# A change to a kernel

A Trainium2 kernel in raw Bass. Each change is traced through the code before it is run; then its result is given, and at the end why.

## The inputs

From the reference program:

~~~python
D_MODEL = 1024
BATCH = 1
SEQ = 256
DEPTH = 2
N_A_LAYERS = DEPTH // 2
N_B_LAYERS = DEPTH - N_A_LAYERS
A_CHUNK = 128
A_GROUPS = 8
A_WIDTH = 2 * D_MODEL
A_GROUP_DIM = A_WIDTH // A_GROUPS
B_HEADS = 16
B_HEAD_DIM = D_MODEL // B_HEADS
B_BLOCK = 256
B_TOPK = 3
B_QCHUNK = 32
N_EXPERTS = 64
TOP_K = 8
N_GROUPS = 8
TOPK_GROUPS = 4
EXPERT_DIM = 256
SHARED_DIM = 256
ROUTED_SCALE = 2.5
MOE_ROW_BLOCK = 128
RMS_EPS = 1e-6
LN_EPS = 1e-5
NEG_INF = -1e30
POOL_GROUPS = 4
POOL_GROUP_DIM = 128
POOL_WIDTH = POOL_GROUPS * POOL_GROUP_DIM
POOL_WINDOWS = (2, 4, 8, 16)
LRU_HEADS = 10
LRU_HEAD_DIM = 128
LRU_WIDTH = LRU_HEADS * LRU_HEAD_DIM
CONV_WIDTH = 4
LRU_C = 8.0
D_FF = 2816
EPS = 1e-6
IN_WIDTH = POOL_WIDTH + 2 * LRU_WIDTH + 2 * D_MODEL
_drawn_inputs = setup_inputs
def setup_inputs(seed=0):
    out = dict(first_inputs(seed))
    for name, value in second_inputs(seed + 1).items():
        if name != "x":
            out[name + "_2"] = value
    return out
def setup_inputs(seed=0):
    import zlib
    import numpy as np
    out = dict(_drawn_inputs(seed))
    spreads = {}
    factors = {'norm_mix': 8.0,
     'norm_ffn': 2.809,
     'a_b_in': 8.0,
     'a_ln_g': 8.0,
     'a_ln_b': 8.0,
     'a_b_s': 8.0,
     'kv_norm': 8.0,
     'kv_ada_b': 8.0,
     'norm_ffn1_2': 4.689,
     'norm_mix_2': 3.841,
     'pool_b_2': 54.765,
     'conv_b_2': 3.251,
     'lru_b_a_2': 48.228,
     'lru_b_x_2': 24.067,
     'norm_ffn2_2': 5.632,
     'final_norm_2': 8.777}
    for name, (base, spread) in spreads.items():
        noise = np.random.default_rng([zlib.crc32(name.encode()), seed]).standard_normal(out[name].shape)
        drawn = base * np.exp(spread * noise) if base else spread * noise
        out[name] = __import__('jax').numpy.asarray(drawn.astype(out[name].dtype))
    for name, factor in factors.items():
        out[name] = (out[name] * factor).astype(out[name].dtype)
    return out
~~~

## The kernel

This version passes the check below. Parts that the changes do not touch are left out, as marked.

~~~python
import math
from contextlib import ExitStack
import concourse.bass as bass
from concourse import mybir
F32 = mybir.dt.float32
F32R = mybir.dt.float32r
U32 = mybir.dt.uint32
I32 = mybir.dt.int32
ALU = mybir.AluOpType
ACT = mybir.ActivationFunctionType
AX = mybir.AxisListType
P = 128
D = 1024
K = D // P
S = 256
# ... lines 16 to 30 left out
OVER = 38
# ... lines 32 to 46 left out
GROUPS_PER_TURN = 4
# ... lines 48 to 71 left out
def moe_units():
    quarters = {"T": 4, "M": 2, "L": 1, "O": 1}
    places = {"T": list(range(TOPS)), "M": list(range(TOPS, TOPS + MIDS)), "L": list(range(TOPS + MIDS, E))}
    over = list(range(OVER))
# ... lines 76 to 80 left out
    for kind in kinds:
        unit, at = [], 0
        for c in kind:
            width = quarters[c] * QUARTER
            if c == "O":
                unit.append(("over", over.pop(0), at, width))
# ... lines 87 to 90 left out
        assert at == P
        units.append(tuple(unit))
    assert not over and not any(places.values())
    return units, order
MOE, PLACE_OF = moe_units()
NP = len(MOE)
BATCHES = NP // 2
OVER_PAIR = {blk[1]: p for p, unit in enumerate(MOE) for blk in unit if blk[0] == "over"}
# ... lines 99 to 104 left out
assert len(GRANULES) % BASE_RING == 0
# ... lines 106 to 119 left out
def m_order(m):
    seq = ["rank", "turnr", "index", "g0_3", "prefix", "turnw", "over", "S0"]
# ... lines 122 to 129 left out
class Books:
    def __init__(self):
        self.n = {}
        self.at = {}
    def book(self, what, key, count=1):
        self.at[what, key] = self.n.get(what, 0)
        self.n[what] = self.at[what, key] + count
    def own(self, bk, key, count=1):
        self.book(bk, key, count)
        self.book("own" + bk, key, count)
    def pair(self, key, count, own=True):
        book = self.own if own else self.book
        book("G", key, (count + 1) // 2)
        book("U", key, count // 2)
    def norm(self, n):
        for bk in "GUBM":
            if n not in GAINED_NORMS:
                self.own(bk, "norm_" + NORMS[n])
            elif bk in "BM":
                self.book(bk, "norm_" + NORMS[n])
    def row(self, key):
        for bk in "MB":
            self.own(bk, "row_" + key)
    def swiglu(self, key, groups):
        self.book("unit", key, 3 * groups)
        self.book("down", key, groups)
# ... lines 156 to 162 stand in the diff
    before = [who for i in sorted(SCALED_BY) if i < n for who in SCALED_BY[i]]
    return sum(by in who for who in before + list(SCALED_BY[n][:t + 1]))
def qkv_bank(f):
    return ("Y", 0) if f == 0 else (pair_bank(f), f // 2 - (f % 2 == 0))
def gate_bank(hd):
    return "UG"[hd % 2]
def book_all():
    b = Books()
    b.norm(0)
    b.book("Y", "ada_first")
    b.book("B", "gm_in1")
    b.own("B", "ws")
    b.own("M", "ws")
    b.book("unit", "gm", GM_UNITS)
    b.book("down", "gm", CHUNK_GROUPS)
    b.book("half", "gm", 3)
# ... lines 179 to 182 left out
    for m in range(2):
        b.norm(1 + 2 * m)
        key = f"moe{m}"
# ... lines 186 to 188 left out
        for f, bk in enumerate("UGB"):
# ... lines 190 to 192 left out
        b.book("G", key + "pairs", NP)
        for p in range(NP):
            if p // 2 + 1 < BATCHES:
                b.own("U", f"{key}g{p // 2 + 1}_{2 * (p % 2) + 1}")
            b.own("U", f"{key}down{p}")
        b.own("B", key + "pairs", NP)
        b.book("half", key, 3)
        if m == 0:
            b.norm(2)
            b.book("half", "at", 3)
            b.book("unit", "at", 16)
            b.book("down", "at", 4)
            for bk, count in (("Y", 1), ("G", 5), ("U", 6)):
                b.book(bk, "qkv", count)
            b.book("M", "ada_at", 2)
            b.book("B", "ada_at")
            for bk, count in (("G", PAIRS), ("U", PAIRS), ("B", PAIRS // 2), ("M", PAIRS // 2)):
                b.own(bk, "heads", count)
            b.row("at")
    for l in range(LAYERS):
        b.norm(5 + 3 * l)
        b.swiglu(f"ffn1_{l}", FF_UNITS)
        b.book("half", f"ffn1_{l}", 3)
        b.norm(6 + 3 * l)
        b.book("unit", f"mix_{l}", IN_UNITS + 8 + POOL_UNITS + LRU_UNITS + 4)
        b.book("down", f"mix_{l}", 2 + 5 + 4)
        b.pair(f"in_{l}", IN_FIRST, own=False)
        b.book("B", f"in1_{l}")
        for bk in "MB":
            b.own(bk, f"pool_{l}")
        b.pair(f"gates_{l}", LH)
        for f in range(IN_FIRST, IN_UNITS):
            b.book(pair_bank(f), f"in_{l}_{f}")
        b.book("Y", f"gl_{l}")
        b.book("half", f"lru_{l}", 3)
        b.book("half", f"mix_{l}", 3)
        for bk in "GUBM":
            b.book(bk, f"gp_{l}")
            b.book(bk, f"yp_{l}")
        for bk in "GUBM":
            b.book("own" + bk, f"turned_{l}")
            b.book(bk, f"turned_{l}", 0)
        b.norm(7 + 3 * l)
        b.swiglu(f"ffn2_{l}", FF_UNITS)
        b.book("half", f"ffn2_{l}", 3)
    return b
def swiglu_order(groups):
    order = [("gate", 0), ("up", 0)]
    for n in range(1, groups):
        order += [("gate", n), ("up", n), ("down", n - 1)]
    return order + [("down", groups - 1)]
# ... lines 244 to 252 left out
def build(nc, A, out):
    b = book_all()
    with ExitStack() as ctx:
        place = {}
        def sb(name, shape, dt=F32):
            t = ctx.enter_context(nc.sbuf_tensor(name, shape, dt))
            place[name] = nc.sbuf_base - 4 * math.prod(shape[1:])
            return t
        def over(name, home, at, shape, dt=F32):
            return nc.alloc_sbuf_tensor_at(name, shape, dt, offset=place[home] + 4 * at)
        def sem(name):
            return ctx.enter_context(nc.semaphore(name))
        ring = sb("ring", [P, RING, UNIT])
        part_hi = sb("part_hi", [P, SPLIT, UNIT], F32R)
# ... lines 267 to 272 stand in the diff
        h = sb("h", [P, K, S])
        arena = sb("arena", [P, 16448])
        ident = sb("ident", [P, P])
        ones = sb("ones", [P, P])
        mask = sb("mask", [P, KEYS])
        diag = sb("diag", [P, TT, P])
        swi = sb("swi", [P, 4, S])
        silu, hidden = swi[:, 0:2, :], swi[:, 2:4, :]
# ... lines 281 to 285 left out
        before = sb("before", [P, P])
# ... lines 287 to 295 left out
        gated_select = [diag, over("gated_select1", "turned_rank", 0, [P, TT, P])]
# ... lines 297 to 316 left out
        bank = {
            "Y": ctx.enter_context(nc.psum_tensor("Y", [P, TT, D], F32)),
            "G": ctx.enter_context(nc.psum_tensor("G", [P, 2, S], F32)),
            "U": ctx.enter_context(nc.psum_tensor("U", [P, 2, S], F32)),
            "B": ctx.enter_context(nc.psum_tensor("B", [P, 2, S], F32)),
            "M": ctx.enter_context(nc.psum_tensor("M", [P, 2, S], F32)),
# ... lines 323 to 339 left out
        bv_parts = [over("bv_hi", "arena", 6400, [CHUNK_GROUPS, W], F32R), over("bv_lo", "arena", 6656, [CHUNK_GROUPS, W], F32R)]
        bs = wt[0:CHUNK_GROUPS, 0:P]
        bs_parts = [over("bs_hi", "turned_rank", 0, [CHUNK_GROUPS, P], F32R), over("bs_lo", "turned_rank", P, [CHUNK_GROUPS, P], F32R)]
        unit_row = over("unit_row", "arena", 14336, [CHUNK_GROUPS, CHUNK_GROUPS, P], F32R)
        group_hi = over("group_hi", "arena", 10240, [P, 2, TT, W], F32R)
        group_lo = over("group_lo", "arena", 11264, [P, 2, TT, W], F32R)
        wst_parts = [over("wst_hi", "arena", 13312, [P, CHUNK_GROUPS, P], F32R), over("wst_lo", "h", 0, [P, CHUNK_GROUPS, P], F32R)]
# ... lines 347 to 435 left out
        def turned_chunk(n, k):
            if n not in GAINED_NORMS:
                return bank["GUBM"[k // 2]][:, k % 2, :]
            if k % 4 < 2:
                return bank["BM"[k % 4]][:, k // 4, :]
# ... lines 441 to 452 left out
        unit_done = sem("unit_done")
# ... lines 454 to 463 left out
        rows_ready = sem("rows_ready")
# ... lines 465 to 477 left out
        drained = {n: sem("drained" + n) for n in "YGUBM"}
# ... lines 479 to 506 left out
        xr_round = sem("xr_round")
        xr_ready = sem("xr_ready")
        select_ready = sem("select_ready")
        gated_ready = sem("gated_ready")
        base_in = [sem(f"base_in{i}") for i in range(BASE_RING)]
        over_wide_in = [sem(f"over_wide_in{i}") for i in range(OVER_WIDES)]
        over_down_in = [sem(f"over_down_in{i}") for i in range(2)]
# ... lines 514 to 519 stand in the diff
        h_round = sem("h_round")
        shared_first = sem("shared_first")
        gv_ready = sem("gv_ready")
        bias_round = sem("bias_round")
        bias_ready = sem("bias_ready")
        group_round = sem("group_round")
        group_ready = sem("group_ready")
# ... lines 527 to 546 left out
        def arrival(n, turn=0):
            at = order.index(("unit", n)) if n < GM_UNITS else n + RINGED
            return at % RING, turn * (16 * PER_TURN // RING) + 16 * (at // RING + 1)
        def wait_done(eng, n, turn=0):
            eng.wait_ge(unit_done, turn * PER_TURN + (n + 1))
        def wait_full(eng, bk, key, i=0):
# ... lines 553 to 555 left out
        def wait_drained(eng, bk, key, i=0):
            eng.wait_ge(drained[bk], i + (b.at[bk, key] + 1))
        def wait_pair_drained(eng, key, f):
            wait_drained(eng, pair_bank(f), key, f // 2)
        def wait_free(eng, bk, key, i=0):
            n = i + b.at[bk, key]
            if not (isinstance(n, int) and n == 0):
                eng.wait_ge(drained[bk], n)
# ... lines 564 to 580 left out
        for at, name in ((2, "norm_ffn"), (5, "norm_ffn1_2"), (7, "norm_mix_2"), (9, "norm_ffn2_2")):
# ... lines 582 to 602 left out
        def view_a(unit):
            return unit.rearrange("p (k n) -> p k n", k=K)
# ... lines 605 to 607 left out
        def _(eng):
# ... lines 609 to 626 left out
            def wait_eaten(m, g):
# ... lines 628 to 632 left out
                else:
                    wait_full(eng, "B", f"moe{m}pairs", p)
# ... lines 635 to 655 left out
            def load(src, wide, n=None, turn=0):
# ... lines 657 to 667 left out
                eng.dma_start(view_a(dst) if wide == K else view_b(dst), src).then_inc(landed[slot], 16)
# ... lines 669 to 697 left out
            for m in range(2):
# ... lines 699 to 717 left out
                def load_granule(g):
# ... lines 719 to 722 left out
                    place = PLACE_OF[e]
# ... lines 724 to 781 left out
        def _(eng):
# ... lines 783 to 825 left out
            for m in range(LAYERS):
# ... lines 827 to 836 left out
                def load_over_down(j):
                    if j >= 2:
                        wait_full(eng, "B", f"moe{m}pairs", OVER_PAIR[j - 2])
# ... lines 840 to 855 left out
        def _(eng):
            rounded, squared = [0], [0]
            def next_hi(count=1, turn=0):
                for _ in range(count):
                    n = rounded[0]
                    rounded[0] += 1
                    if n >= b.n["unit"]:
                        continue
                    slot, landing = arrival(n, turn)
                    eng.wait_ge(landed[slot], landing)
                    if n >= SPLIT:
                        eng.wait_ge(unit_done, turn * PER_TURN + (n - SPLIT + 1))
                    eng.activation(part_hi[:, n % SPLIT, :], ring[:, slot, :], ACT.Copy).then_inc(hi_ready, 1)
# ... lines 869 to 899 left out
            def gained_out(n, gain):
                i = GAINED_NORMS.index(n)
                for k in range(K):
# ... lines 903 to 906 left out
                    eng.activation(h_hi[:, k, :], turned_chunk(n, k), ACT.Identity, scale=gain[:, k:k + 1]).then_inc(out_round, 1)
            def chunks_out(n, hi, gain, shift):
                use = 0 if n == 0 else 1
                for k in range(K):
# ... lines 911 to 922 left out
                    eng.activation(hi[:, k, :], h_out[:, k, :], ACT.Copy).then_inc(chunk_round, 1)
            def vec(v):
                return ada[:, v * K:(v + 1) * K]
            def experts(m):
# ... lines 927 to 935 left out
                def y_round_out(p):
                    for half, bk in enumerate("UB"):
                        wait_full(eng, "U", f"{key}down{p}") if half == 0 else wait_full(eng, "B", key + "pairs", p)
# ... lines 939 to 944 left out
                for p in range(NP):
# ... lines 946 to 955 left out
                    if m == 1 and p == ROW_PAIRS[1] + 1:
                        eng.dma_start(final_row, A["final_norm"].partition_broadcast(P)).then_inc(final_in, 16)
                    eng.activation(swi[:, p % 2, :], bank["G"][:, 0, :], ACT.Silu).then_inc(silu_ready, 1)
                    if nb < BATCHES:
                        gather_out(nb, f)
                        gather_out(nb, f + 1, "U")
# ... lines 962 to 977 stand in the diff
            def swiglu(key, groups):
                turns = (groups - 2) // GROUPS_PER_TURN
                silu_group(key, 0)
                silu_group(key, 1)
                with eng.Fori(0, turns) as i:
                    for g in range(GROUPS_PER_TURN):
                        silu_group(key, 2 + g, i)
                rounded[0] += (turns - 1) * PER_TURN
                for n in range(2 + turns * GROUPS_PER_TURN, groups):
# ... lines 987 to 990 left out
            eng.activation(cact[:], cvec[:], ACT.Silu).then_inc(cact_ready, 1)
# ... lines 992 to 1000 left out
            next_hi()
            eng.wait_ge(coef_ready, 1)
            chunks_out(0, h_hi, coef[:, 0], vec(0))
            next_hi(SPLIT - 1)
# ... lines 1005 to 1011 left out
            for f in range(16):
                bk = "B" if f == 1 else pair_bank(f)
                wait_done(eng, b.at["unit", "gm"] + f)
                if f == 0:
                    for t, half_bk in enumerate("GU"):
                        eng.activation(vtok[:, t, 0:W], bank[half_bk][:, 0, :], ACT.Gelu_apprx_tanh).then_inc(drained[half_bk], 1)
                elif f < 8:
# ... lines 1019 to 1034 left out
                next_hi()
            for g in range(CHUNK_GROUPS - 1):
                if g + 2 < CHUNK_GROUPS:
                    group_out(g + 2)
                next_hi()
            for m in range(2):
                norm_squares(1 + 2 * m)
                eng.wait_ge(coef_ready, 2 + 3 * m)
                for q, bk in enumerate("GU"):
# ... lines 1044 to 1049 left out
                for q, bk in enumerate("GUBM"):
                    wait_drained(eng, bk, "norm_" + NORMS[1 + 2 * m])
                    part = slice(2 * q, 2 * q + 2)
                    eng.activation(h_hi[:, part, :], h_out[:, part, :], ACT.Copy).then_inc(h_round, 1)
                next_hi()
# ... lines 1055 to 1064 left out
                eng.activation(silu, bank["G"][:], ACT.Silu).then_inc(drained["G"], 1)
# ... lines 1066 to 1121 left out
            for l in range(LAYERS):
# ... lines 1123 to 1135 left out
                def projected(f, more=True):
# ... lines 1137 to 1149 left out
                    if more:
                        next_hi()
# ... lines 1152 to 1161 left out
                next_hi()
# ... lines 1163 to 1174 left out
                for q in range(4):
                    wait_done(eng, unit + IN_UNITS + q)
                    next_hi()
                for j, bk in enumerate("GUBM"):
                    eng.activation(quarter(gpool, j), spread(j), ACT.Sigmoid).then_inc(drained[bk], 1)
                for q in range(4):
                    wait_done(eng, unit + IN_UNITS + 4 + q)
                    next_hi()
# ... lines 1183 to 1189 left out
                next_hi(POOL_UNITS + LRU_UNITS + 4 - 1)
# ... lines 1191 to 1194 left out
                next_hi()
# ... lines 1196 to 1198 left out
        def _(eng):
            mm = eng.matmul
# ... lines 1201 to 1203 left out
            def exact(out, w, x, start, stop, **more):
                mm(out, lhsT=w[0], rhs=x[0], start=start, stop=False, **more)
                mm(out, lhsT=w[0], rhs=x[1], start=False, stop=False, **more)
                return mm(out, lhsT=w[1], rhs=x[0], start=False, stop=stop, **more)
            def up_matmuls(parts, bk, stride2, ready=None, h_parts=(h_hi, h_lo), between=None):
                hi, lo = h_parts
                u = [view_a(p) for p in parts]
                for c in range(2):
                    cs = slice(c, None, 2) if stride2 else slice(c * P, (c + 1) * P)
                    for k in range(K):
                        if ready is not None and c == 0:
                            eng.wait_ge(h_ready, ready + k // 2 + 1)
                        last = exact(bank[bk][:, c, :], [v[:, k, cs] for v in u], (hi[:, k, :], lo[:, k, :]),
                                     k == 0, k == K - 1)
# ... lines 1218 to 1223 stand in the diff
                for k in range(K):
                    if k in (4, 5):
                        wait_drained(eng, "BM"[k - 4], "norm_" + norm)
                    else:
                        eng.wait_ge(lo_early, at + (k + 1 if k < 4 else k - 1))
                    for c, bk in enumerate("GU"):
                        cs = slice(c, None, 2) if stride2 else slice(c * P, (c + 1) * P)
                        last = exact(bank[bk][:, 0, :], [v[:, k, cs] for v in u], (h_hi[:, k, :], h_lo[:, k, :]),
                                     k == 0, k == K - 1)
                last.then_inc(unit_done, 1)
            def first_rows_unit(parts, row, bias_parts):
                u = [view_a(p) for p in parts]
                for bk in "GU":
                    for i, v in enumerate(bias_parts):
                        mm(bank[bk][:, 0, :], lhsT=row, rhs=v[:], start=(i == 0), stop=False)
                for k in range(K):
                    eng.wait_ge(chunk_ready, k + 1)
                    for t, bk in enumerate("GU"):
                        ts = slice(t * P, (t + 1) * P)
                        last = exact(bank[bk][:, 0, :], (h_hi[:, k, ts], h_lo[:, k, ts]), [v[:, k, :] for v in u], False, k == K - 1)
                last.then_inc(unit_done, 1)
            def rows_matmuls(parts, bk, bias=None, h_parts=(h_hi, h_lo)):
                hi, lo = h_parts
                u = [view_a(p) for p in parts]
                for t in range(TT):
                    ts = slice(t * P, (t + 1) * P)
                    if bias is not None:
                        row, bias_parts = bias
                        for i, v in enumerate(bias_parts):
                            mm(bank[bk][:, t, :], lhsT=row, rhs=v[:], start=(i == 0), stop=False)
                    for k in range(K):
                        last = exact(bank[bk][:, t, :], (hi[:, k, ts], lo[:, k, ts]), [v[:, k, :] for v in u],
                                     bias is None and k == 0, k == K - 1)
                last.then_inc(unit_done, 1)
            def down_matmuls(parts, rows, first, end, to=None, halves=False, frees=None):
                u = [view_b(p) for p in parts]
                for t in range(TT):
                    ts = slice(t * P, (t + 1) * P)
                    for half in range(2):
# ... lines 1263 to 1266 left out
                        for c in range(2):
                            hi, lo = rows(c)
                            last = exact(o, (hi[:, ts], lo[:, ts]), [v[:, c, hs] for v in u], first and c == 0, end and c == 1)
                        if halves == "each" and (t, half) != (1, 1):
                            last.then_inc(half_done, 1)
                last.then_inc(unit_done, 1)
            def split_rows(n, turn=0):
                eng.wait_ge(rows_ready, turn * GROUPS_PER_TURN + (n + 1))
                return lambda c: (rows_hi[:, n % 2, c, :], rows_lo[:, n % 2, c, :])
            def h_rows(q):
                return lambda c: (h_hi[:, 2 * q + c, :], h_lo[:, 2 * q + c, :])
            def norm_turn(n):
                for t in range(TT):
# ... lines 1280 to 1283 left out
                    for q in range(4):
                        bk = ("BM", "GUBM")[n not in GAINED_NORMS][q:q + 1]
# ... lines 1286 to 1289 left out
                            last = eng.transpose(turned_chunk(n, k)[:, t * P:(t + 1) * P], scaled[:, t, k::K], ident[:])
                        if t == 1:
                            last.then_inc(bank_turned if n in GAINED_NORMS else filled[bk], 1)
            def swiglu(key, groups, ready):
                unit0 = b.at["unit", key]
                def up_first():
# ... lines 1296 to 1308 stand in the diff
                def group(n, turn=0):
                    up_part(n, turn)
                    down_part(n - 1, turn)
                up_first()
                group(1)
                turns = (groups - 2) // GROUPS_PER_TURN
                with eng.Fori(0, turns) as i:
                    for g in range(GROUPS_PER_TURN):
                        group(2 + g, i)
                for n in range(2 + turns * GROUPS_PER_TURN, groups):
                    group(n)
                down_part(groups - 1, end=True)
            def keep_busy(bk, key, count):
                wait_free(eng, bk, key)
                for _ in range(count):
                    mm(bank[bk][:].rearrange("p a s -> p (a s)"), lhsT=y_hi[:, 0:P], rhs=y_hi[:, 0:HALF], start=True, stop=True)
            def experts(m, ready):
                key, pairs = f"moe{m}", f"moe{m}pairs"
                unit0 = b.at["unit", key]
                odd = b.at["down", key] % 2
# ... lines 1329 to 1334 left out
                def landed_wide(p, tile, half):
                    kind, n, _, _ = MOE[p][tile]
                    if kind == "over":
# ... lines 1338 to 1341 left out
                def landed_down(p, tile):
                    kind, n, _, _ = MOE[p][tile]
                    if kind == "over":
# ... lines 1345 to 1347 left out
                def shared_down(rows, parts, n):
                    t, half = n // 2, n % 2
                    ts, hs = slice(t * P, (t + 1) * P), slice(half * HALF, (half + 1) * HALF)
                    u = [view_b(v) for v in parts]
                    for c in range(2):
                        hi, lo = rows(c)
                        last = exact(Y[:, t, hs], (hi[:, ts], lo[:, ts]), [v[:, c, hs] for v in u], c == 0, False)
                    if n == 3:
                        last.then_inc(unit_done, 1)
                def shared_rows(c):
                    if c == 0:
                        eng.wait_ge(shared_first, m + 1)
                    else:
                        eng.wait_ge(rows_ready, b.at["down", key] + 1)
                    return rows_hi[:, odd, c, :], rows_lo[:, odd, c, :]
                def ranks():
# ... lines 1364 to 1366 left out
                    mm(Mf[:, 0, 0:E], lhsT=before[:], rhs=taken[:, 0, :], start=True, stop=True, skip_group_check=True)
                    mm(Mf[:, 0, E:2 * E], lhsT=ones[:], rhs=taken[:, 0, :], start=True, stop=False, skip_group_check=True)
                    mm(Mf[:, 0, E:2 * E], lhsT=before[:], rhs=taken[:, 1, :], start=False, stop=True, skip_group_check=True)
                    for t in range(TT):
                        mm(Mf[0:E, 1, 0:1], lhsT=taken[:, t, :], rhs=ones[:, 0:1], start=(t == 0), stop=(t == 1),
                           skip_group_check=True)
                    for t in range(TT):
                        last = mm(Mf[0:E, 1, E:2 * E], lhsT=ones[:, 0:E], rhs=taken[:, t, :], start=(t == 0), stop=(t == 1),
                                  skip_group_check=True)
# ... lines 1376 to 1402 left out
                def over_tables():
                    eng.wait_ge(pick_ready, m + 1)
                    wait_drained(eng, "M", key + "turnw")
                    wait_free(eng, "M", key + "over")
# ... lines 1407 to 1414 left out
                    mm(Mf_row[:, at:at + OVER], lhsT=expert_row[:], rhs=owner[:, E:], start=True, stop=True,
                       skip_group_check=True).then_inc(filled["M"], 1)
                def first_gather():
# ... lines 1418 to 1420 left out
                    for t in range(TT):
                        eng.wait_ge(xr_ready, TT * m + t + 1)
                        for f, bk in enumerate("UGBM"):
                            for c in range(2):
                                k = 2 * f + c
                                rhs = select[:, (1 + odd) % 2, t, :]
                                mm(bank[bk][:, c, :], lhsT=xr_hi[:, t, k, :], rhs=rhs, start=(t == 0 and c == 0), stop=False,
                                   skip_group_check=True)
                                last = mm(bank[bk][:, c, :], lhsT=xr_lo[:, t, k, :], rhs=rhs, start=False, stop=(t == 1),
                                          skip_group_check=True)
# ... lines 1431 to 1449 left out
                def up(p, ks):
                    if ks[0] == 0:
                        if p:
                            wait_drained(eng, "U" if p > 1 else "M", f"{key}g{p // 2}_3")
                        wait_free(eng, "G", pairs, p)
                    for k in ks:
# ... lines 1456 to 1459 left out
                        for tile, first, width in column_tiles(p):
                            at = (p % 2) * P + first
                            last = mm(bank["G"][first:first + width], lhsT=gathered[p // 2 % 2][:, k, at:at + width],
                                      rhs=units[tile][:, :, k % (K // 2), :], start=(k == 0), stop=(k == K - 1),
                                      skip_group_check=True)
# ... lines 1465 to 1468 left out
                def turn_hidden(p):
                    wait_drained(eng, "G", pairs, p)
# ... lines 1471 to 1474 left out
                def down(p):
                    wait_drained(eng, "M", f"{key}T{p}")
                    u = [landed_down(p, tile) for tile in range(len(MOE[p]))]
                    for half, bk in enumerate("UB"):
                        wait_free(eng, "U", f"{key}down{p}") if half == 0 else wait_free(eng, "B", pairs, p)
                        for c in range(2):
                            for tile, first, width in column_tiles(p):
                                rows = slice(first, first + width)
                                last = mm(bank[bk][rows].rearrange("p a s -> p (a s)"),
                                          lhsT=turned_hidden[:, p % 2, c, rows],
                                          rhs=u[tile][:, c, half * HALF:(half + 1) * HALF], start=(c == 0), stop=(c == 1),
                                          skip_group_check=True)
                        last.then_inc(filled[bk], 1)
                def scatter(p, t, half):
                    wait_drained(eng, "U", f"{key}down{p}") if half == 0 else wait_drained(eng, "B", pairs, p)
# ... lines 1490 to 1497 left out
                def gain_row_half(half):
# ... lines 1499 to 1501 left out
                    mm(Mf[:].rearrange("p a s -> p (a s)"), lhsT=ones[:], rhs=part, start=True, stop=True).then_inc(filled["M"], 1)
# ... lines 1503 to 1517 left out
                for q, bk in enumerate("GU"):
                    parts = wait_unit(unit0 + q)
# ... lines 1520 to 1522 left out
                parts = wait_unit(unit0 + 2)
# ... lines 1524 to 1628 left out
            for n in range(GM_UNITS):
                if n < 16:
                    parts = wait_unit(n)
# ... lines 1632 to 1637 left out
                    if n == 1:
                        wait_free(eng, "B", "gm_in1")
# ... lines 1640 to 1658 left out
            for m in range(2):
# ... lines 1660 to 1688 left out
                def first_queries(parts):
# ... lines 1690 to 1695 left out
                    last.then_inc(unit_done, 1)
                for f in range(12):
                    parts = wait_unit(at0 + f)
# ... lines 1699 to 1728 left out
                def values(pair):
# ... lines 1730 to 1733 left out
                    for t in range(TT):
                        for head in range(2):
                            rows = slice(DH * head, DH * head + DH)
                            at = (2 * pair + head) * DH
                            last = mm(bank[bk][rows, 0, t * P:S], lhsT=va[:, t, at:at + DH],
                                      rhs=pt[:, pair % 2, head, 2 * t * P:(2 + t) * P], start=(t == 0), stop=(t == 1),
                                      skip_group_check=True)
# ... lines 1741 to 1748 left out
                for q in range(4):
                    if q == 3:
                        row_fill("at", gain_diag)
                    down_matmuls(wait_unit(at0 + 12 + q), split_rows(b.at["down", "at"] + q), q == 0, q == 3,
                                 halves="each" if q == 3 else False)
            for l in range(LAYERS):
# ... lines 1755 to 1758 left out
                for f in range(IN_UNITS):
                    parts = wait_unit(unit + f)
# ... lines 1761 to 1765 left out
                    if f == 1:
                        wait_free(eng, "B", f"in1_{l}")
# ... lines 1768 to 1792 left out
                down = b.at["down", f"mix_{l}"]
                for q in range(POOL_UNITS):
                    down_matmuls(wait_unit(unit + 20 + q), split_rows(down + q), q == 0, q == POOL_UNITS - 1, spread,
                                 frees=f"yp_{l}")
                wait_drained(eng, "Y", f"gl_{l}")
                for q in range(LRU_UNITS):
                    down_matmuls(wait_unit(unit + 22 + q), split_rows(down + 2 + q), q == 0, q == LRU_UNITS - 1,
# ... lines 1800 to 1809 left out
                def first_split(c):
                    if c == 0:
                        eng.wait_ge(first_rows, l + 1)
                    else:
                        eng.wait_ge(rows_ready, down + 7 + 1)
                    return rows_hi[:, (down + 7) % 2, c, :], rows_lo[:, (down + 7) % 2, c, :]
                for q in range(4):
                    down_matmuls(wait_unit(unit + 27 + q), split_rows(down + 7 + q) if q else first_split, q == 0, q == 3,
# ... lines 1818 to 1821 left out
        def _(eng):
# ... lines 1823 to 1861 left out
            def split(src, n, read=None, turn=0):
                if read is not None:
                    wait_done(eng, read, turn)
                hi = rows_hi[:, n % 2]
                eng.tensor_copy(hi, src).then_inc(rows_round, 1)
                eng.wait_ge(rows_round, turn * GROUPS_PER_TURN + (n + 1))
                eng.tensor_tensor(rows_lo[:, n % 2], src, hi.bitcast(F32), ALU.subtract).then_inc(rows_ready, 1)
            def split_first(src, n, read):
                wait_done(eng, read)
                hi, lo = rows_hi[:, n % 2], rows_lo[:, n % 2]
                link(eng.tensor_copy(hi[:, 0, :], src[:, 0, :]))
                eng.tensor_tensor(lo[:, 0, :], src[:, 0, :], hi[:, 0, :].bitcast(F32), ALU.subtract).then_inc(first_rows, 1)
                eng.tensor_copy(hi[:, 1, :], src[:, 1, :]).then_inc(rows_round, 1)
                eng.wait_ge(rows_round, n + 1)
                eng.tensor_tensor(lo[:, 1, :], src[:, 1, :], hi[:, 1, :].bitcast(F32), ALU.subtract).then_inc(rows_ready, 1)
            def chunks_rest(n, hi, lo, gain, shift):
                use = 0 if n == 0 else 1
                for first in (0, 4):
# ... lines 1880 to 1884 left out
                    for k in range(first, first + 4):
                        eng.wait_ge(chunk_round, K * use + k + 1)
                        eng.tensor_tensor(lo[:, k, :], h_out[:, k, :], hi[:, k, :].bitcast(F32), ALU.subtract).then_inc(chunk_ready, 1)
            def split_h(src, key, hi=h_hi, lo=h_lo):
                halves = []
                for q, bk in enumerate("GUBM"):
                    part = slice(2 * q, 2 * q + 2)
                    wait_drained(eng, bk, key)
                    halves.append(mark(eng.tensor_copy(hi[:, part, :], src[:, part, :])))
                    lo_h(src, q, halves, hi, lo)
            def lo_h(src, q, halves, hi, lo):
                part = slice(2 * q, 2 * q + 2)
                eng.wait_ge(dve_step, halves[q])
                eng.tensor_tensor(lo[:, part, :], src[:, part, :], hi[:, part, :].bitcast(F32), ALU.subtract)\
# ... lines 1899 to 1909 left out
            def gained_rest(n, gain):
                for k in range(K):
                    eng.wait_ge(out_round, K * GAINED_NORMS.index(n) + k + 1)
                    eng.scalar_tensor_tensor(out=h_lo[:, k, :], in0=turned_chunk(n, k), scalar=gain[:, k:k + 1],
                                             in1=h_hi[:, k, :].bitcast(F32), op0=ALU.mult, op1=ALU.subtract)\
                       .then_inc({4: drained["B"], 5: drained["M"]}.get(k, lo_early), 1)
# ... lines 1916 to 1944 left out
                    if i < 3:
                        eng.wait_ge(half_done, b.at["half", key] + i + 1)
                    else:
                        norm_scale(norm, (0,))
                        wait_done(eng, last_unit)
                    add_half(t, half, gain, row)
# ... lines 1951 to 1967 stand in the diff
                turns = (groups - 2) // GROUPS_PER_TURN
                hidden_group(key, 1)
                with eng.Fori(0, turns) as i:
                    for g in range(GROUPS_PER_TURN):
                        hidden_group(key, 2 + g, i)
                split_off[0] += (turns - 1) * PER_TURN
                for n in range(2 + turns * GROUPS_PER_TURN, groups):
# ... lines 1975 to 1987 left out
            def experts(m):
                key, pairs = f"moe{m}", f"moe{m}pairs"
                odd = b.at["down", key] % 2
# ... lines 1991 to 2008 left out
                def rank_experts():
# ... lines 2010 to 2016 left out
                    link(eng.tensor_reduce(place_of, keys[:, 1, :], AX.X, ALU.add))
# ... lines 2018 to 2020 left out
                    eng.tensor_copy(turned_rank[:], Mf[0:E, 0, :]).then_inc(drained["M"], 1)
# ... lines 2022 to 2028 left out
                def over_blocks():
# ... lines 2030 to 2032 left out
                    eng.tensor_reduce(wanted, need[:, 0:8], AX.X, ALU.add)
                    link(eng.tensor_reduce(given, need[:, 8:12], AX.X, ALU.add))
# ... lines 2035 to 2037 left out
                def tables_out(p):
                    wait_full(eng, "M", f"{key}S{p}")
                    eng.tensor_reduce(slot_gate[:, p % 2:p % 2 + 1], Mf[:, 0, :], AX.X, ALU.max)
# ... lines 2041 to 2051 left out
                    eng.tensor_copy(wt[:], Mf[0:E, 0, :]).then_inc(drained["M"], 1)
                def over_tables_out():
                    wait_full(eng, "M", key + "over")
# ... lines 2055 to 2060 left out
                    wait_drained(eng, "M", key + "over")
                def gated_hidden(p):
                    eng.wait_ge(silu_ready, NP * m + p + 1)
                    wait_drained(eng, "M", f"{key}S{p}")
                    eng.scalar_tensor_tensor(out=swi[:, 2 + p % 2, :], in0=bank["G"][:, 1, :], scalar=slot_gate[:, p % 2:p % 2 + 1],
                                             in1=swi[:, p % 2, :], op0=ALU.mult, op1=ALU.mult).then_inc(drained["G"], 1)
# ... lines 2067 to 2084 left out
                    eng.tensor_copy(late_row, Mf[:].rearrange("p a s -> p (a s)")).then_inc(drained["M"], 1)
# ... lines 2086 to 2091 left out
                wait_drained(eng, "G", key)
                wait_done(eng, b.at["unit", key] + 1)
                eng.wait_ge(rows_ready, b.at["down", key])
                hi, lo = rows_hi[:, odd], rows_lo[:, odd]
                link(eng.tensor_tensor(hidden[:, 0, :], silu[:, 0, :], bank["U"][:, 0, :], ALU.mult))
                link(eng.tensor_copy(hi[:, 0, :], hidden[:, 0, :]))
                eng.tensor_tensor(lo[:, 0, :], hidden[:, 0, :], hi[:, 0, :].bitcast(F32), ALU.subtract).then_inc(shared_first, 1)
# ... lines 2099 to 2103 left out
                eng.tensor_tensor(hidden[:, 1, :], silu[:, 1, :], bank["U"][:, 1, :], ALU.mult).then_inc(drained["U"], 1)
                wait_drained(eng, "U", key)
                eng.tensor_copy(hi[:, 1, :], hidden[:, 1, :]).then_inc(rows_round, 1)
                eng.wait_ge(rows_round, b.at["down", key] + 1)
                eng.tensor_tensor(lo[:, 1, :], hidden[:, 1, :], hi[:, 1, :].bitcast(F32), ALU.subtract).then_inc(rows_ready, 1)
# ... lines 2109 to 2120 left out
                eng.tensor_copy(blocks_to, Mf[0:E, 0, 0:1]).then_inc(drained["M"], 1)
# ... lines 2122 to 2211 left out
            def moments(n):
                wait_pair_drained(eng, "gm_in", 2 * n)
                if n == 0:
                    wait_drained(eng, "B", "gm_in1")
# ... lines 2216 to 2224 left out
            for f, bk in enumerate("BM"):
                wait_full(eng, bk, "ws")
                hi, lo = [w[:, 4 * f:4 * f + 4, :] for w in wst_parts]
# ... lines 2228 to 2277 left out
            for m in range(2):
# ... lines 2279 to 2390 left out
                for q in range(4):
                    wait_drained(eng, "B", "heads", q)
# ... lines 2393 to 2410 left out
            for l in range(LAYERS):
# ... lines 2412 to 2428 left out
                wait_drained(eng, "B", f"in1_{l}")
# ... lines 2430 to 2458 left out
                unit, down = b.at["unit", f"mix_{l}"], b.at["down", f"mix_{l}"]
# ... lines 2460 to 2566 left out
~~~

## The check

Each version is built for the chip and then run in the instruction-level simulator with its race detector on. The run must end, and the outputs must be finite and agree with the reference within bounds. A version can fail by a data race, a semaphore race, a deadlock, NaN or inf, wrong values, a read of memory that it has not written, or a refusal by the build. The simulator fills memory that was never written with NaN and refuses most reads of bytes that still belong to an earlier tile. The race detector takes semaphore waits and drains, with what follows from them, as order. Queue order serves between TensorE's matmuls and transposes, except in the row-tile case below; on another engine it does not order a compute instruction's write after an earlier compute instruction's read, whatever the distance. It also counts as data races, when nothing orders them, two engines on one PSUM bank and 32-partition quadrant, reads included; two matmuls from different row tiles of one tiling mode into one bank and quadrant; and two Pool instructions in which different Q7 cores both read or both write the same 16 partitions, the cores being counted from each operand's start partition. A wait on an engine's compute instruction covers its earlier compute instructions. Most reads of SBUF or PSUM bytes last written under another tensor's name are refused, padding included.

## Change 1, to the kernel above

~~~diff
--- before.py
+++ after.py
@@ -156,7 +156,9 @@
         self.book("G", key, groups)
         self.book("U", key, groups)
         if key.startswith("ffn"):
-            self.book("B", "up0_" + key)
+            self.book("B", key, groups)
+            self.book("M", key, groups - 1)
+            self.book("gated", key, groups - 1)
 def pair_bank(f):
     return "GU"[f % 2]
 def scaled_count(n, t, by):
@@ -267,6 +269,8 @@
         part_lo = sb("part_lo", [P, SPLIT, UNIT], F32R)
         h_hi = sb("h_hi", [P, K, S], F32R)
         h_lo = sb("h_lo", [P, K, S], F32R)
+        assert place["h_lo"] == place["h_hi"] + 4 * K * S
+        h_both = over("h_both", "h_hi", 0, [P, 2, K, S], F32R)
         rows_hi = sb("rows_hi", [P, 2, 2, S], F32R)
         rows_lo = sb("rows_lo", [P, 2, 2, S], F32R)
         x = sb("x", [P, TT, D])
@@ -514,6 +518,8 @@
         pair_half = sem("pair_half")
         pair_up = sem("pair_up")
         silu_ready = sem("silu_ready")
+        gate_out = sem("gate_out")
+        hidden_out = sem("hidden_out")
         y_round = sem("y_round")
         scattered = sem("scattered")
         h_ready = sem("h_ready")
@@ -962,16 +968,14 @@
                 root_table()
                 y_round_out(NP - 1)
             def silu_group(key, n, turn=0):
-                wait_done(eng, b.at["unit", key] + max(3 * n - 1, 0), turn)
-                if n == 1:
-                    wait_drained(eng, "B", "up0_" + key)
-                elif n:
-                    eng.wait_ge(drained["U"], turn * GROUPS_PER_TURN + (b.at["U", key] + n))
                 if n == 0:
+                    wait_done(eng, b.at["unit", key])
                     for c, bk in enumerate("GU"):
                         eng.activation(silu[:, c, :], bank[bk][:, 0, :], ACT.Silu).then_inc(drained[bk], 1)
                 else:
-                    eng.activation(silu, bank["G"][:], ACT.Silu).then_inc(drained["G"], 1)
+                    wait_drained(eng, "G", key, turn * GROUPS_PER_TURN + n)
+                    wait_drained(eng, "U", key, turn * GROUPS_PER_TURN + n)
+                    eng.activation(silu, silu, ACT.Silu).then_inc(gate_out, 1)
                 if n == FF_UNITS - 1:
                     root_table()
                 next_hi(2 if n == 0 else 3, turn)
@@ -1218,6 +1222,14 @@
                     if c == 0 and between is not None:
                         between()
                 last.then_inc(unit_done, 1)
+            def up_both(parts, banks):
+                hi, lo = [view_a(p) for p in parts]
+                for c, bk in enumerate(banks):
+                    for k in range(K):
+                        mm(bank[bk][:], lhsT=hi[:, k, c::2], rhs=h_both[:, :, k, :], start=(k == 0), stop=False, skip_group_check=True)
+                        last = mm(bank[bk][:, 0, :], lhsT=lo[:, k, c::2], rhs=h_hi[:, k, :], start=False, stop=(k == K - 1),
+                                  skip_group_check=True)
+                last.then_inc(unit_done, 1)
             def first_up(parts, stride2, norm):
                 u = [view_a(p) for p in parts]
                 at = 6 * GAINED_NORMS.index(NORMS.index(norm))
@@ -1296,13 +1308,14 @@
                     for bk in "GU":
                         wait_free(eng, bk, key)
                     first_up(wait_unit(unit0), True, ready)
-                    wait_free(eng, "B", "up0_" + key)
+                    wait_free(eng, "B", key)
                     up_matmuls(wait_unit(unit0 + 1), "B", True)
                 def up_part(n, turn=0):
-                    for q, bk in enumerate("GU"):
+                    for q, banks in enumerate(("GU", "BM")):
                         parts = wait_unit(unit0 + 3 * n - 1 + q, turn)
-                        wait_free(eng, bk, key, turn * GROUPS_PER_TURN + n)
-                        up_matmuls(parts, bk, True)
+                        for bk in banks:
+                            wait_free(eng, bk, key, turn * GROUPS_PER_TURN + (n - (bk == "M")))
+                        up_both(parts, banks)
                 def down_part(n, turn=0, end=False):
                     parts = wait_unit(unit0 + 3 * n + 4 - end * 2, turn)
                     down_matmuls(parts, split_rows(b.at["down", key] + n, turn), n == 0, end, halves="each" if end else False)
@@ -1951,17 +1964,28 @@
             def hidden_group(key, n, turn=0):
                 i4 = turn * GROUPS_PER_TURN
                 next_lo(1, turn)
-                wait_drained(eng, "G", key, i4 + n)
                 if n == 0:
+                    wait_drained(eng, "G", key)
                     wait_drained(eng, "U", key)
-                wait_done(eng, b.at["unit", key] + max(3 * n, 1), turn)
-                eng.wait_ge(rows_ready, i4 + (b.at["down", key] + n))
-                bk = "B" if n == 0 else "U"
-                eng.tensor_tensor(hidden, silu, bank[bk][:], ALU.mult).then_inc(drained[bk], 1)
-                if n == 0:
-                    wait_drained(eng, "B", "up0_" + key)
+                    wait_done(eng, b.at["unit", key] + 1)
+                    eng.wait_ge(rows_ready, b.at["down", key])
+                    eng.tensor_tensor(hidden, silu, bank["B"][:], ALU.mult).then_inc(drained["B"], 1)
+                    wait_drained(eng, "B", key)
                 else:
-                    wait_drained(eng, "U", key, i4 + n)
+                    wait_done(eng, b.at["unit", key] + (3 * n - 1), turn)
+                    for c, bk in enumerate("GU"):
+                        o = bank[bk]
+                        eng.tensor_reduce(silu[:, c, :], o[:].rearrange("p a s -> p s a"), AX.X, ALU.add).then_inc(drained[bk], 1)
+                    wait_done(eng, b.at["unit", key] + 3 * n, turn)
+                    eng.wait_ge(rows_ready, i4 + (b.at["down", key] + n))
+                    for c, bk in enumerate("BM"):
+                        o = bank[bk]
+                        eng.tensor_reduce(hidden[:, c, :], o[:].rearrange("p a s -> p s a"), AX.X, ALU.add).then_inc(drained[bk], 1)
+                    wait_drained(eng, "B", key, i4 + n)
+                    wait_drained(eng, "M", key, i4 + (n - 1))
+                    eng.wait_ge(gate_out, i4 + (b.at["gated", key] + n))
+                    eng.tensor_tensor(hidden, hidden, silu, ALU.mult).then_inc(hidden_out, 1)
+                    eng.wait_ge(hidden_out, i4 + (b.at["gated", key] + n))
                 split(hidden, b.at["down", key] + n, None, turn)
                 next_lo(1 if n in (0, FF_UNITS - 1) else 2, turn)
             def swiglu(key, groups):
~~~

### Trace

1. Hunks in order.
- Books.swiglu: for ffn keys, B books `groups` under `key` in place of one "up0_" entry, M books `groups - 1`, and a new book "gated" takes `groups - 1`.
- `h_both`: a new name [P, 2, K, S] F32R laid over `h_hi` and `h_lo`, with an adjacency assert.
- Two new semaphores, `gate_out` and `hidden_out`.
- ScalarE `silu_group`: for n ≥ 1 it waits on drained G and U, then runs Silu in place on `silu` and increments `gate_out`. The old waits on unit_done, B and U go.
- TensorE `up_both`: per bank, an N=512 matmul with rhs `h_both[:, :, k, :]`, then a matmul onto `[:, 0, :]` with rhs `h_hi`.
- `up_first` waits for B under `key`; `up_part` uses banks GU for the gate unit and BM for the up unit.
- VectorE `hidden_group`: for n ≥ 1, reduces G and U into `silu`, B and M into `hidden`, multiplies in place, then splits.

2. Booking and group counts. D_FF = 2816 gives 11 groups of 256, if FF_UNITS is 11; its definition is left out. Then turns = 9 // 4 = 2, the loop covers n = 2..9 and the tail n = 10. Increments per swiglu:
- G and U: one by ScalarE at n = 0, ten by VectorE, total 11, booked 11.
- B: one at n = 0, ten reduces, total 11, booked 11.
- M: ten reduces, booked 10.
- `gate_out` and `hidden_out`: ten each, "gated" booked 10.
All totals agree with the books.

3. Wait values. Let g, bB, bM, ga be the book starts.
- `wait_free(G, n)` waits for drained G ≥ g + n. At n = 1 that is ScalarE's Silu of group 0; at n = 10 the reduce of group 9.
- B at n = 1 waits bB + 1, the `tensor_tensor` of group 0.
- M at n = 1 waits bM + 0, all earlier M users; at n = 2, bM + 1, the reduce of group 1; at n = 10, bM + 9.
- ScalarE at n = 1 waits G ≥ g + 2, the reduce of group 1. TensorE cannot refill G for n = 2 before that value, so the count is unambiguous.
- VectorE waits `gate_out` ≥ ga + n: ga + 1 for the first increment at n = 1. In the loop, turn 1 with n = 5 gives 4 + ga + 5, group 9.
Each wait is met by one particular increment.

4. Is M free at n = 1 after a gained norm? `gained_rest` increments drained M at k = 5, and `Books.norm` books B and M once for gained norms. bM includes that increment, so the wait bM + 0 covers the VectorE read, which itself waited on `out_round` for the ScalarE read. The same holds for B with `wait_free(eng, "B", key)`. Later users of M take their values from the books, which now include the ten new entries.

5. Is `silu` overwritten too early? The reduce into `silu` at group n follows the multiply of group n − 1 on VectorE, and `eng.wait_ge(hidden_out, ...)` sits between them. For n = 1 the earlier reader is the multiply of group 0, closed by `wait_drained(eng, "B", key)`. ScalarE's in-place Silu of group n − 1 is covered by the `gate_out` wait. ScalarE's Silu at n reads after drained G and U. No gap here.

6. Is `hidden` overwritten too early? Its last reader is the subtraction in `split` of group n − 1, which increments `rows_ready`. The reduces wait `rows_ready ≥ i4 + down + n` first. The multiply waits on drained B and M for its own reduces, and `split` follows the `hidden_out` wait. Closed by those three lines.

7. PSUM conflicts. VectorE reads G and U after `wait_done(unit + 3n − 1)` while TensorE writes B and M; these are different banks, each tensor being [P, 2, 256] fp32, 2 KiB. It reads B and M after `wait_done(unit + 3n)`, while TensorE writes Y. ScalarE no longer reads G for n ≥ 1, so no two engines meet on a bank.

8. Deadlock. TensorE gate n needs the G/U reduces of n − 1, which need unit 3n − 4 done. The up unit n needs the B/M reduces of n − 1. `down_part(n − 1)` needs `rows_ready`, which needs `gate_out` of n − 1. ScalarE reaches that Silu after `next_hi(3)` of group n − 2, whose waits involve earlier units. The old code held ScalarE until unit 3n − 1 was done; the new wait implies the same plus one reduce. The `next_lo` lines are left out. No cycle appears in the printed lines.

9. Accumulation. At k = 0 the N=512 matmul with `start=True` writes the whole bank: half 0 gets w_hi·h_hi, half 1 gets w_hi·h_lo. The second matmul adds w_lo·h_hi onto half 0, where the bits are set. The Trainium skill, page "PSUM — Partial Sum Buffer", states that a matmul without the first flag adds where the written-bit is set and that one output may fill 512 fp32 columns. The reduce over `a` sums the halves, giving the three terms of `exact`. `c::2` matches `stride2`, and chunk c lands in `silu[:, c, :]` or `hidden[:, c, :]` as before. The arithmetic is unchanged.

10. Operand legality. The rhs is [128, 2, 256] with a step of K·S = 2048 elements, inside one partition row of `h_both` (4096 elements). The reduce has one PSUM input and an SBUF fp32 output. The assert holds if the two 8192-byte allocations are consecutive, which the order of the `sb` calls gives. `h_both` adds no space.

11. Who writes `h_both` under that name? No printed line does. `gained_out` writes `h_hi[:, k, :]`, `gained_rest` writes `h_lo[:, k, :]`, and `chunks_out`, `split_h` and `lo_h` write through `h_hi` and `h_lo` too. The diff adds no write to `h_both` and does not redefine `h_hi` or `h_lo` as views of it. `over` makes a separate tensor with `alloc_sbuf_tensor_at`. The first read is `rhs=h_both[:, :, 0, :]` in `up_both`, group 1 of `ffn1_0`, bank G. `first_up` has just read these bytes as `h_hi` and `h_lo`, written under those names by the norm before it. The check refuses most reads of bytes last written under another tensor's name. This read is exactly that, on every schedule.

12. Is that read also unordered? `first_up` waits `lo_early` and drained B and M for all eight chunks, and the waits precede `up_both` on TensorE. The data is complete, so the fault is the name and not a race.

13. Weighing. Counts, waits, banks and accumulation flags close. No printed line points to a build refusal, though the strided F32R moving operand is new. The one certain fault is the read of `h_both` in step 11, met at the first `up_both` matmul of the first FFN. The forecast is a refused read of memory holding another tensor's data.

Verdict before the run: it reads memory that it has not written, or goes out of bounds (chance of passing: 6 in 100).

### Result

The version read memory that it had not written, or went out of bounds.

~~~text
RuntimeError: Attempt to read data for sbuf tensor h_both_49 (id: 11) accessed memory that's potentially conflicting with
  - h_hi (line 260, 
~~~

## Trying a fix

Step 11 names this fault: `h_both_49 (id: 11)` is read while its bytes stand under `h_hi`, allocated at line 260; the message is cut there. One tensor must own both halves. Step 8 also misses a likely deadlock: `next_lo(1, turn)` precedes the reduces, `next_hi(3)` follows them.

~~~diff
--- before.py
+++ after.py
@@ -268,8 +268,8 @@
         part_hi = sb("part_hi", [P, SPLIT, UNIT], F32R)
         part_lo = sb("part_lo", [P, SPLIT, UNIT], F32R)
-        h_hi = sb("h_hi", [P, K, S], F32R)
-        h_lo = sb("h_lo", [P, K, S], F32R)
-        assert place["h_lo"] == place["h_hi"] + 4 * K * S
-        h_both = over("h_both", "h_hi", 0, [P, 2, K, S], F32R)
+        h_both = sb("h_both", [P, 2, K, S], F32R)
+        h_hi, h_lo = h_both[:, 0], h_both[:, 1]
+        place["h_hi"] = place["h_both"]
+        place["h_lo"] = place["h_both"] + 4 * K * S
         rows_hi = sb("rows_hi", [P, 2, 2, S], F32R)
         rows_lo = sb("rows_lo", [P, 2, 2, S], F32R)
@@ -974,4 +974,5 @@
                         eng.activation(silu[:, c, :], bank[bk][:, 0, :], ACT.Silu).then_inc(drained[bk], 1)
                 else:
+                    next_hi(1, turn)
                     wait_drained(eng, "G", key, turn * GROUPS_PER_TURN + n)
                     wait_drained(eng, "U", key, turn * GROUPS_PER_TURN + n)
@@ -979,5 +980,5 @@
                 if n == FF_UNITS - 1:
                     root_table()
-                next_hi(2 if n == 0 else 3, turn)
+                next_hi(2, turn)
             def swiglu(key, groups):
                 turns = (groups - 2) // GROUPS_PER_TURN
~~~

All writes through `h_hi` and `h_lo` now carry the name `h_both`, at the same addresses and with the same space total. Both place entries remain for overlays. One weight rounding moves ahead of ScalarE's drained waits, so `next_lo(1, turn)` can be met before the reduces; each group still rounds three units. The risks are a left-out line that needs a tensor handle rather than a view, and a further fault behind the first read. Chance of passing: 77 in 100.

The patched version passed the check.

The run confirms that one allocation ends the refusal. The name part leaves addresses and accesses as they were, so for this fault it only quiets the check: the same bytes are written and read as before. It gives up nothing of the change; the patched version was not run on a chip. The forecast's "each group still rounds three units" is false: group 0 rounds two. The likely deadlock is a guess at left-out `next_lo` lines, and no run tested the `next_hi` hunks alone.

## Why change 1 failed

The deciding rule is the check's: most reads of bytes last written under another tensor's name are refused, and this matmul operand's is one of them. Before the change, the FFN's up matmuls read these bytes only as `h_hi` and `h_lo`, the names that wrote them. For this fault only the checker objects: both names have the same addresses, and the waits in `first_up` put all eight chunks before the read. On a chip this is not run.

The trace in hindsight. Step 11 decided it.

Step 8 has two false counts. Group 0 ends in `next_hi(2)`, not `next_hi(3)`. The other is "the same plus one reduce". ScalarE waits on drained G and drained U, which are two reduces, and `next_lo(1, turn)` stands before both on VectorE. Its general account also fails at n = 1: the gate unit waits for ScalarE's Silu of group 0, not for reduces, and `down_part(0)` needs no `gate_out`. Its "No cycle appears" covers only the printed lines, without the body of `next_lo`. The run stopped at a read of `h_both`, so that doubt stays open for the failing version. The patched version moved one `next_hi` ahead of those waits, so its pass does not confirm step 8, nor the claim of step 13 that the waits close.

Step 9 goes too far with "The arithmetic is unchanged". The three products are the same, but w_hi·h_lo is now summed apart in half 1 and added by the reduce, so the fp32 rounding can differ.

Step 2 rested on a guessed FF_UNITS of 11, and the tail values of step 3 follow from it. The first result settles part of step 10: the adjacency assert held and the build accepted the strided F32R operand.

To carry over. When a change lays a new tensor over existing ones to read them as one operand, check who last wrote those bytes and under which name. Allocating the combined tensor and taking the parts as slices of it keeps writer and reader on one name.
